# A change to a kernel

A Trainium2 kernel in raw Bass. Each change is traced through the code before it is run; then its result is given, and at the end why.

## The inputs

From the reference program:

~~~python
D_MODEL = 1024
BATCH = 1
SEQ = 256
DEPTH = 2
CHUNK = 64
HEAD_DIM = 64
SSM_WIDTH = D_MODEL // 4
ATT_WIDTH = (D_MODEL - SSM_WIDTH) // 2
RET_WIDTH = D_MODEL - SSM_WIDTH - ATT_WIDTH
ATT_HEADS = ATT_WIDTH // HEAD_DIM
RET_HEADS = RET_WIDTH // HEAD_DIM
IN_COLS = 3 * ATT_WIDTH + 4 * RET_WIDTH + SSM_WIDTH
ATT_LEFT_CHUNKS = 8
ATT_BAND = (ATT_LEFT_CHUNKS + 1) * CHUNK
REL_CLIP = 256
ROPE_BASE = 10000.0
SSM_GROUP = 16
SSM_GROUPS = SSM_WIDTH // SSM_GROUP
SSM_STATE = 64
PEER_HEADS = 8
PEER_TOPK = 16
PEER_NKEYS = 128
PEER_QDIM = 256
PEER_N = PEER_NKEYS * PEER_NKEYS
PEER_BLOCK = 128
EPS = 1e-6
kernel_name = 'hybrid_streaming_encoder_block'
~~~

The reference program's inputs, by name, type and shape:

~~~text
x: float32 [1, 256, 1024]
c: float32 [1, 1024]
w_ada: float32 [2, 1024, 6144]
b_ada: float32 [2, 6144]
norm_mix: float32 [2, 1024]
norm_ffn: float32 [2, 1024]
w_in: float32 [2, 1024, 2944]
rel_bias: float32 [2, 6, 513]
ssm_lambda_re: float32 [2, 16, 64]
ssm_lambda_im: float32 [2, 16, 64]
ssm_log_dt: float32 [2, 16]
ssm_b_re: float32 [2, 16, 64, 16]
ssm_b_im: float32 [2, 16, 64, 16]
ssm_c_re: float32 [2, 16, 16, 64]
ssm_c_im: float32 [2, 16, 16, 64]
ssm_d: float32 [2, 256]
w_glu: float32 [2, 256, 512]
merge_gain: float32 [2, 1024]
w_out: float32 [2, 1024, 1024]
peer_w_q: float32 [2, 1024, 2048]
peer_subkeys: float32 [2, 8, 2, 128, 128]
peer_u: float32 [2, 16384, 1024]
peer_v: float32 [2, 16384, 1024]
final_norm: float32 [1024]
~~~

## The kernel

This version passes the check below. Parts that the changes do not touch are left out, as marked.

~~~python
import math
from contextlib import ExitStack
import numpy as np
import concourse.bass as bass
from concourse import mybir
F32 = mybir.dt.float32
F32R = mybir.dt.float32r
U32 = mybir.dt.uint32
BF16 = mybir.dt.bfloat16
ALU = mybir.AluOpType
ACT = mybir.ActivationFunctionType
AX = mybir.AxisListType
P = 128
L = 2
D = 1024
T = 256
KT = D // P
# ... lines 18 to 27 left out
IN_TILES = IN_COLS // P
# ... lines 29 to 48 left out
NM = NE - AHEAD
# ... lines 50 to 60 left out
def trunk(nc, xT, c, cols, fcol, w_ada, w_in, w_out, w_q, w_glu, rel_bias, b_re, b_im, c_re, c_im,
          subkeys, u_tab, v_tab, ident_c, iota_c, decay_c, rope_c, perm_c, mask_c, outT):
    ctx = ExitStack()
    with ctx:
# ... lines 65 to 67 left out
        def sem(name):
            return ctx.enter_context(nc.semaphore(name))
# ... lines 70 to 94 left out
        MT = at("merged_T", 21504, [P, KT, T])
        MTH = at("merged_T_hi", 10240, [P, KT, T], F32R)
        MTL = at("merged_T_lo", 12544, [P, KT, T], F32R)
# ... lines 98 to 146 left out
        RING = at("weight_ring", 34816, [P, 4, D])
# ... lines 148 to 153 left out
        RAWG = (at("u_ahead_even", 43008, [P, KT, P]), RING[:, 3, :].rearrange("p (k n) -> p k n", n=P))
# ... lines 155 to 160 left out
        KEPT = nc.dram_tensor("gelu_kept", (L, P, AHEAD, T), F32, kind="Internal").ap()
# ... lines 162 to 165 left out
        WQH = at("w_q_hi", 38912, [P, 3, KT, P], F32R)
        WQL = at("w_q_lo", 41984, [P, 3, KT, P], F32R)
# ... lines 168 to 177 left out
        COLS = at("cols", 52480, [P, L, C_ALL])
# ... lines 179 to 192 left out
        PS = ctx.enter_context(nc.psum_tensor("ps", [P, 8, 512], F32))
# ... lines 194 to 244 left out
        ssm_a = sem("ssm_angle_in")
        ssm_s = sem("ssm_sine_out")
        bt_done = sem("b_masked")
        bu_mm = sem("bu_product")
        bu_ev = sem("bu_taken")
        xs_done = sem("states_done")
        cf_done = sem("cf_done")
        sy_mm = sem("ssm_y_product")
        sy_in = sem("ssm_y_sum")
        sy_gelu = sem("ssm_gelu_done")
        glu_mm = sem("glu_product")
        glu_gate = sem("glu_gate_done")
        merged = sem("merged_done")
        mt_mm = sem("merged_transposed")
        mt_ev = sem("merged_T_taken")
        wo_mm = sem("w_out_product")
# ... lines 261 to 266 stand in the diff
        ks_ev = sem("key_scores_taken")
        gate_in = sem("gate_shifted")
        gate_exp = sem("gate_exp")
        gates_ready = sem("gates_ready")
        pickt_mm = sem("picks_transposed")
        pickt = sem("picks_T_taken")
        onehot = sem("gate_onehots_done")
        in_ssm = sem("in_ssm_tables")
        ident_ready = sem("ident_bf16_ready")
        wq_hi = sem("w_q_hi_done")
        wq_split = sem("w_q_split")
        f_done = sem("ssm_factors_done")
        act_step = sem("scalar_step")
        pool_step = sem("gpsimd_step")
        glu_read = sem("glu_taken")
        rot_read = sem("rotation_product_taken")
# ... lines 283 to 310 left out
        h32_done = sem("h_fp32_done")
        ahead_mm = sem("ahead_scores")
        ahead_gelu = sem("ahead_gelu_done")
        ahead_prod = sem("ahead_gated_product")
        ahead_hi = sem("ahead_gated_hi_done")
        ahead_split = sem("ahead_gated_split")
        acc_half = sem("first_tokens_summed")
        acc_ev = sem("mixed_first_tokens_taken")
        acc_ev1 = sem("mixed_last_tokens_taken")
        acc_mm = sem("mixed_transposed")
        NSTREAM = IN_TILES + KT + 16
        assert NSTREAM % 4 == 3
        def ring_pos(l, n):
            full, slot = (NSTREAM + 1) // 4 + NM // 2, n % 4
            return slot, 16 * (l * full - (l if slot == 3 else 0) + n // 4 + 1)
        def expert_pos(l, v, b):
# ... lines 327 to 334 stand in the diff
            return in_ahead[a % A_RING], 16 * (l * len(range(a % A_RING, A_TOP, A_RING)) + a // A_RING + 1)
        def ahead_summed(l, a):
            place = AHEAD_PLACE[a]
            return ahead_low[place], 16 * (l * AHEAD_PLACE.count(place) + AHEAD_PLACE[:a + 1].count(place))
        TILE_IN, TILE_OUT, TILE_Q = 0, IN_TILES, IN_TILES + KT
        IN_ORDER = [21, 22, 9, 10, 11, 12, 13, 14, 0, 1, 2, 3, 4, 5, 6, 7, 8, 15, 16, 17, 18, 19, 20]
        ADA_BEHIND = [16 + min(8, 2 * max(0, n - 3)) for n in range(15)] + [26, 28, 30, 32, 32, 32, 32, 32, 32, 40]
        N_PROJ = 20
        MT_ORDER = MT_FIRST + MT_LAST
        W_OUT_AT = [14, 15, 0, 1, 2, 3, 4, 5]
        block = ctx.enter_context(nc.Block())
        @block.sync
        def _(sp):
            for l in range(L):
                def ada(m):
                    if m >= 8:
                        sp.wait_ge(ada_used, m - 7)
                    sp.dma_start(ADA[:, m % 8, :], w_ada[0, m * P:(m + 1) * P, :]).then_inc(in_ada[m % 8], 16)
                def stream(n):
                    slot, value = ring_pos(l, n)
                    if n >= 4:
                        m = n - 4
                        if m < TILE_OUT:
                            g, a = divmod(m - 14, 3)
                            if m < 14:
                                sp.wait_ge(proj_mm, l * N_PROJ + m + 1)
                            elif a < 2:
                                sp.wait_ge(wide_mm, l * 6 + 2 * g + a + 1)
# ... lines 363 to 370 stand in the diff
                            sp.wait_ge(wq_split, l * 16 + m - TILE_Q + 1)
                    if n < TILE_OUT:
                        src = w_in[l, IN_ORDER[n]]
                    elif n < TILE_Q:
                        src = w_out[l, n - TILE_OUT]
                    else:
                        src = w_q[l, n - TILE_Q]
                    sp.dma_start(RING[:, slot, :], src).then_inc(in_ring[slot], 16)
                if l == 0:
                    sp.dma_start(COLS[:, :, :], cols).then_inc(in_cols, 16)
                    sp.dma_start(IOTA[:, :], iota_c).then_inc(in_iota, 16)
                    sp.dma_start(CB[:, :], bass.AP(c.tensor, 0, [[0, P], [1, D]])).then_inc(in_c, 16)
                    for m in range(4):
                        ada(m)
                    sp.dma_start(X[:, :, :], xT.rearrange("(k p) t -> p k t", p=P)).then_inc(in_x, 16)
                    sp.dma_start(IDENT[:, :], ident_c).then_inc(in_const, 16)
                    sp.dma_start(FCOL[:, :], fcol).then_inc(in_small, 16)
                    sp.dma_start(MASK[:, :], mask_c).then_inc(in_small, 16)
                    for m in range(4, 16):
                        ada(m)
# ... lines 391 to 408 left out
                sp.dma_start(MT[:, 0, 0:P], perm_c).then_inc(in_perm, 16)
# ... lines 410 to 413 left out
                for n in range(4, NSTREAM):
# ... lines 415 to 418 left out
                    while l == 0 and m < ADA_BEHIND[min(n, len(ADA_BEHIND) - 1)]:
                        ada(m)
# ... lines 421 to 426 left out
                for v in (0, 1):
                    for e in (0, 1):
                        slot, _ = expert_pos(l, v, e)
                        last = NSTREAM - 1 - (NSTREAM - 1 - slot) % 4
                        if slot == 3:
                            break
                        sp.wait_ge(wq_split, l * 16 + last - TILE_Q + 1)
                        sp.dma_start(RING[:, slot, :], (v_tab if v else u_tab)[l, e]).then_inc(in_ring[slot], 16)
                sp.wait_ge(wq_split, l * 16 + 13)
# ... lines 436 to 442 left out
                for i in range(A_GATE):
# ... lines 444 to 446 left out
                    elif i % 2:
                        sp.dma_start(RING[:, 3, :], v_tab[l, 1]).then_inc(in_ring[3], 16)
                    sp.wait_ge(ahead_gelu, l * AHEAD + A_TOP + i + 1)
                    sp.dma_start(KEPT[l, :, A_TOP + i, :], GEG[:, i % 4, :]).then_inc(kept_late[i % 4], 16)
                def expert_tile(e, b):
                    sp.wait_ge(u_split, e + (l * NM + 1))
                    sp.dma_start(RING[:, b, :], u_tab[l, e + 2]).then_inc(in_ring[b], 16)
                    sp.wait_ge(v_split, e + (l * NE + 1))
                    sp.dma_start(RING[:, 2 + b, :], v_tab[l, e + 2]).then_inc(in_ring[2 + b], 16)
# ... lines 456 to 501 left out
            for half in range(2):
                k = half * KT // 2
                sp.wait_ge(normed, 2 * L * KT + k + KT // 2)
# ... lines 505 to 508 left out
        def _(pe):
            mm = nc.tensor.matmul
            def keep_clock(n, count):
                for _ in range(count):
                    mm(PS[:, 7 if n % 2 else 3, 0:P], IDENT[:, :], IDENT[:, :], start=True, stop=True)
            def sum_squares(n, ks=range(KT)):
                pe.wait_ge(ones_ready, n // 2 + 1)
                bank = 4 * (n % 2)
                for k in ks:
                    if n % 2 and k == KT - 2:
                        keep_clock(n, 4)
                    elif n and n % 2 == 0:
# ... lines 521 to 525 left out
                if k == KT - 1:
# ... lines 527 to 532 left out
                    if n < 2 * L:
                        keep_clock(n, 6 if n else 10)
            for l in range(L):
# ... lines 536 to 538 left out
                def tile(n):
                    slot, value = ring_pos(l, n)
                    if n not in loaded:
                        pe.wait_ge(in_ring[slot], value)
                        loaded.add(n)
                    return RING[:, slot, :].rearrange("p (k n) -> p k n", n=P)
# ... lines 545 to 604 left out
                for a in range(6):
                    last = mm(ps[:, a * T:(a + 1) * T], MT[:, 0, 0:P], QK[:, a, :], start=True, stop=True)
# ... lines 607 to 652 left out
                last.then_inc(ry_mm, 1)
                for h in range(NH):
                    mm(PS[:, 2, h * HD:(h + 1) * HD], PT[:, h, :], VA[:, 0, h * HD:(h + 1) * HD], start=True, stop=True)
                for h in range(NH):
                    o = PS[:, 3, h * HD:(h + 1) * HD]
                    mm(o, PT[:, 6 + 2 * h, :], VA[:, 0, h * HD:(h + 1) * HD], start=True, stop=False)
                    last = mm(o, PT[:, 7 + 2 * h, :], VA[:, 1, h * HD:(h + 1) * HD], start=False, stop=True)
                last.then_inc(ao_mm, 1)
                project_wide([21, 22])
                for part, ks in enumerate((MT_FIRST, MT_LAST)):
                    pe.wait_ge(merged, 2 * l + part + 1)
                    for k in ks:
                        for t in range(TT):
                            o = MT_AT[k] + t * P
                            last = nc.tensor.transpose(ps[:, o:o + P], MERGED[:, t, k * P:(k + 1) * P], IDENT[:, :])
                    last.then_inc(mt_mm, 1)
# ... lines 669 to 689 stand in the diff
                                last = mm(out, lo[:, k, :], MTH[:, k, :], start=False, stop=(i == KT - 1))
                    else:
                        w = tile(TILE_OUT + d)
                        for i, k in enumerate(MT_ORDER):
                            if d == 0:
                                pe.wait_ge(mt_ev, l * KT + i + 1)
                            last = mm(ps[:, o:o + T], w[:, k, :], MT[:, k, :], start=(i == 0), stop=(i == KT - 1))
                    last.then_inc(wo_mm, 1)
                    if d == KT - 2:
                        sum_squares(2 * l + 1, range(4))
                sum_squares(2 * l + 1, range(4, KT))
                pe.wait_ge(in_sub, 16 * (l + 1))
                def key_scores(n):
                    g = l * 16 + n
                    pe.wait_ge(q_ev, g + 1)
                    if n >= 2:
                        pe.wait_ge(ks_ev, g - 1)
                    for t in range(TT):
                        last = mm(PS[:, 6 + n % 2, t * P:(t + 1) * P], QT[:, n % 2, t * P:(t + 1) * P],
                                  SUBT[:, n, :], start=True, stop=True)
                    last.then_inc(ks_mm, 1)
                def ahead(a):
                    pe.wait_ge(*ahead_summed(l, a))
                    if a >= 2:
                        pe.wait_ge(ahead_gelu, l * AHEAD + a - 1)
                    hi, lo, out = UAH[AHEAD_PLACE[a]], UAL[AHEAD_PLACE[a]], PS[:, 2 + a % 2, 0:T]
                    for k in range(KT):
                        mm(out, hi[:, k, :], HH[:, k, :], start=(k == 0), stop=False)
                        mm(out, hi[:, k, :], HL[:, k, :], start=False, stop=False)
# ... lines 719 to 725 stand in the diff
                for n in range(16):
                    if n == 0:
                        pe.wait_ge(wq_split, l * 16 + 2)
                        for k in range(KT):
                            pe.wait_ge(h_split, l * KT + k + 1)
                            for b in range(2):
                                last = query(b, k)
                                if k == KT - 1:
                                    last.then_inc(q_mm, 1)
                    elif n >= 2:
                        pe.wait_ge(wq_split, l * 16 + n + 1)
                        pe.wait_ge(q_ev, l * 16 + n - 1)
                        for k in range(KT):
                            last = query(n, k)
                        last.then_inc(q_mm, 1)
                    if n:
# ... lines 742 to 847 left out
            sum_squares(2 * L)
        @block.gpsimd
        def _(pool):
            nc.gpsimd.memset(ZERO4[:, :], 0.0).then_inc(zeros_ready, 1)
            pool.wait_ge(zeros_ready, 1)
            gp = nc.gpsimd
# ... lines 854 to 858 left out
            for l in range(L):
                pool.wait_ge(in_small, 32)
                pool.wait_ge(in_ssm, 80 * (l + 1))
                for n, bt in enumerate((BTRE, BTIM)):
                    for half in range(2):
                        last = gp.tensor_scalar(bt[:, :, half * STATES:(half + 1) * STATES], BRAW[:, n, :, :],
# ... lines 865 to 868 left out
                gp.memset(CFRE[:, :, :], 0.0)
                gp.memset(CFIM[:, :, :], 0.0)
                gp.tensor_tensor(CTMP[:, 0, :, :], CRAW[:, 0, :, :], bc(13), ALU.mult)
                gp.tensor_tensor(CTMP[:, 1, :, :], CRAW[:, 1, :, :], bc(14), ALU.mult)
                gp.tensor_tensor(CTMP[:, 2, :, :], CRAW[:, 0, :, :], bc(14), ALU.mult)
                step(gp.tensor_tensor(CTMP[:, 3, :, :], CRAW[:, 1, :, :], bc(13), ALU.mult))
                gp.tensor_tensor(CTMP[:, 0, :, :], CTMP[:, 0, :, :], CTMP[:, 1, :, :], ALU.subtract)
                step(gp.tensor_tensor(CTMP[:, 2, :, :], CTMP[:, 2, :, :], CTMP[:, 3, :, :], ALU.add))
                for n, (cf, sign) in enumerate(((CFRE, 1.0), (CFIM, -1.0))):
                    for g in range(2):
                        rows = slice(g * STATES, (g + 1) * STATES)
                        last = gp.tensor_scalar(cf[rows, :, GCH * g:GCH * (g + 1)], CTMP[rows, 2 * n, :, :], sign, None, ALU.mult)
                last.then_inc(cf_done, 1)
                def add_raw(a):
                    pool.wait_ge(ahead_cut, l * A_TOP + a + 1)
                    place = AHEAD_PLACE[a]
                    gp.dma_start(UAL[place][:, :, :], u_tab[l, NM + a].rearrange("p (k n) -> p k n", n=P),
                                 accum_op=ALU.add).then_inc(ahead_low[place], 16)
# ... lines 887 to 894 stand in the diff
                    add_raw(a)
                def copy_keys(b, tok):
                    nc.gpsimd.tensor_tensor(KEY4[:, b, 0:4], SELT[:, 1, bass.ds(tok, 4)], ZERO4[:, :], ALU.add).then_inc(key_copied, 1)
                def key_onehots(b):
                    for q in range(4):
                        last = nc.gpsimd.tensor_scalar(OHB[:, POOL_GROUPS[b] % 4, q, :], IOTA[:, 0:P], KEY4[:, b, q:q + 1], None,
                                                       ALU.is_equal)
                    last.then_inc(key_onehot, 1)
                done = l * 8 * KB
                pool.wait_ge(pickt, l + 1)
                copy_keys(0, 0)
                for b in range(KB):
                    pool.wait_ge(key_copied, done + b + 1)
                    if POOL_GROUPS[b] >= 4:
                        pool.wait_ge(w_mm, l * 64 + POOL_GROUPS[b] - 3)
# ... lines 910 to 920 left out
                            pool.wait_ge(key_onehot, i * KB + (done + 1))
                            copy_keys(0, i * 32 + 32)
                        else:
                            pool.wait_ge(key_onehot, i * KB + (done + b + 2 - KB))
                            copy_keys(b + 1, i * 32 + 4 * POOL_GROUPS[b + 1])
                        key_onehots(b)
                for b in range(KB):
                    pool.wait_ge(key_copied, done + 7 * KB + b + 1)
                    pool.wait_ge(w_mm, l * 64 + 53 + POOL_GROUPS[b])
                    if b < KB - 1:
                        pool.wait_ge(key_onehot, done + 7 * KB + b + 2 - KB)
                        copy_keys(b + 1, 7 * 32 + 4 * POOL_GROUPS[b + 1])
                    key_onehots(b)
        @block.scalar
        def _(act):
# ... lines 936 to 958 stand in the diff
                        if n % 2 and k == 6:
                            w_q_high(n // 2, 1)
                        act.wait_ge(x_ready, (n - 1) * KT + k + 1)
                    fn(SQ[:, k, :], X[:, k, :], ACT.Square).then_inc(squared, 1)
                act.wait_ge(var_done, n + 1)
                fn(RS[:, :], RS[:, :], ACT.Sqrt).then_inc(std_done, 1)
            def shift(n, which):
                for k in range(KT):
                    act.wait_ge(normed, n * KT + k + 1)
                    fn(HT[:, k, :], HT[:, k, :], ACT.Identity, bias=MODS[n // 2][:, which, k:k + 1]).then_inc(h_done, 1)
            for l in range(L):
                def ssm_exp(l, n):
                    if n:
                        act.wait_ge(ssm_e, l + 1)
                        fn(SV[:, 2, :], SV[:, 1, :], ACT.Exp).then_inc(ssm_x, 1)
# ... lines 974 to 979 left out
                def trig(l, u, step):
# ... lines 981 to 984 left out
                    elif step == 1:
                        act.wait_ge(act_step, 4 * l + 2 * u + 1)
                        fn(sin[:, :, :], sin[:, :, :], ACT.Sin)
                    elif step == 2:
                        fn(cos[:, :, :], cos[:, :, :], ACT.Square).then_inc(act_step, 1)
                    else:
                        act.wait_ge(act_step, 4 * l + 2 * u + 2)
                        fn(cos[:, :, :], cos[:, :, :], ACT.Copy, scale=-2.0, bias=1.0).then_inc(ssm_s, 1)
# ... lines 993 to 1007 left out
                def taken(j):
                    o, scale = place[j]
                    act.wait_ge(proj_mm, l * N_PROJ + j + 1)
                    if scale is None:
                        for parity in range(2):
                            last = fn(o[:, parity, :], PS[:, 5 + j % 3, 0:T], ACT.Copy, scale=MASK[:, 6 + parity:7 + parity])
                        last.then_inc(proj_ev, 1)
                    else:
                        fn(o, PS[:, 5 + j % 3, 0:o.shape[-1]], ACT.Copy).then_inc(proj_ev, 1)
# ... lines 1017 to 1019 left out
                    for step in range(4):
                        trig(0, 1, step)
                for j in range(5, 13):
                    taken(j)
                act.wait_ge(sy_in, l + 1)
                fn(YG[:, :, :], YG[:, :, :], ACT.Gelu_apprx_tanh).then_inc(sy_gelu, 1)
                taken(13)
                act.wait_ge(glu_mm, l + 1)
                fn(ZG[:, :, :], PS[:, 3:5, SW:2 * SW], ACT.Sigmoid).then_inc(glu_gate, 1)
                for j in range(14, 16):
                    taken(j)
                act.wait_ge(att_sub, l + 1)
                fn(SAB[:, :], SAB[:, :], ACT.Exp).then_inc(att_exp, 1)
                taken(16)
                taken(17)
                act.wait_ge(pt_mm, l + 1)
# ... lines 1036 to 1042 stand in the diff
                fn(RMS[:, :], RMS[:, :], ACT.Sqrt).then_inc(mstd, 1)
                for j in range(18, N_PROJ):
                    act.wait_ge(proj_mm, l * N_PROJ + j + 1)
                    fn(GR[:, j - 18, :], PS[:, 5 + j % 3, 0:AW], ACT.Silu).then_inc(proj_ev, 1)
                for part, ks in enumerate((MT_FIRST, MT_LAST)):
                    act.wait_ge(mt_mm, 2 * l + part + 1)
                    for k in ks:
# ... lines 1050 to 1058 stand in the diff
                    fn(HH[:, k, :], HT[:, k, :], ACT.Identity, bias=MODS[l][:, SH2, k:k + 1]).then_inc(h_hi, 1)
                w_q_high(l, 2)
                def cut_ahead(a):
                    place = AHEAD_PLACE[a]
                    act.wait_ge(*ahead_loaded(l, a))
                    if place >= 4:
                        act.wait_ge(q_mm, l * 16 + 16)
                    elif a >= 4:
                        before = max(b for b in range(a) if AHEAD_PLACE[b] == place)
                        act.wait_ge(ahead_mm, l * AHEAD + before + 1)
                    if a and a + 2 < A_TOP:
                        act.wait_ge(ahead_cut, l * A_TOP + a)
                        nc.scalar.dma_start(RAWU[(a + 2) % A_RING][:, :, :], u_tab[l, NM + a + 2].rearrange(
                            "p (k n) -> p k n", n=P)).then_inc(in_ahead[(a + 2) % A_RING], 16)
                    fn(UAH[place][:, :, :], RAWU[a % A_RING][:, :, :], ACT.Copy)
                    fn(UAL[place][:, :, :], RAWU[a % A_RING][:, :, :], ACT.Copy, scale=-1.0).then_inc(ahead_cut, 1)
# ... lines 1075 to 1077 left out
                for n in range(16):
# ... lines 1079 to 1081 left out
                    fn(QT[:, n % 2, :], PS[:, 4 + n % 2, 0:T], ACT.Copy).then_inc(q_ev, 1)
                    if n + 3 < 16:
                        w_q_high(l, n + 3)
# ... lines 1085 to 1101 left out
                fn(SELT[:, :, :].rearrange("p a (t k) -> p a t k", t=TT), PS[:, 0:TT, 0:3 * P].rearrange("p t (a k) -> p a t k", a=3),
                   ACT.Copy).then_inc(pickt, 1)
                def apply_gates(c, i, tok):
                    act.wait_ge(onehot, l * 64 + i * 8 + c + 1)
                    for q in range(4):
                        last = fn(OHA[:, c % 4, q, :], OHA[:, c % 4, q, :], ACT.Copy, scale=SELT[:, 2, tok + q:tok + q + 1])
                    last.then_inc(onehot_gated, 1)
                def gates(c, i, tok):
                    act.wait_ge(w_mm, l * 64 + i * 8 + c + 1)
                    fn(WT[:, :, tok:tok + 4], PS[:, c % 4, :].rearrange("p (t i) -> p i t", t=4), ACT.Copy).then_inc(w_ev, 1)
# ... lines 1112 to 1129 left out
                def u_high(e, b, i):
                    slot, n = expert_pos(l, 0, b)
                    act.wait_ge(in_ring[slot], i * 16 + n * 16)
                    return fn(UH[:, b, :, :], RING[:, slot, :].rearrange("p (k n) -> p k n", n=P), ACT.Copy).then_inc(u_hi, 1)
                def v_high(e, b, i):
                    slot, n = expert_pos(l, 1, b)
                    act.wait_ge(in_ring[slot], i * 16 + n * 16)
                    return fn(VH[:, b, :], RING[:, slot, :], ACT.Copy).then_inc(v_hi, 1)
                def gelu(e, b):
                    act.wait_ge(s_mm, e + 1)
                    fn(GE[:, b, :], PS[:, 4 + b, T:2 * T], ACT.Copy).then_inc(s_low, 1)
# ... lines 1141 to 1167 left out
                for t in range(AHEAD):
                    act.wait_ge(in_tail[t % TAIL_RING], 16 * (len(range(t % TAIL_RING, AHEAD, TAIL_RING)) * l + t // TAIL_RING + 1))
                    act.wait_ge(v_used, l * NE + NM + t - 1)
                    fn(VH[:, t % 2, :], RAWV[t % TAIL_RING][:, :], ACT.Copy).then_inc(v_hi, 1)
                    if l < L - 1:
                        if t in (0, 1):
                            ssm_exp(l + 1, t)
                        elif t == 2:
                            ssm_sine(l + 1)
                        elif 9 <= t < 13:
                            trig(l + 1, 0, t - 9)
                        elif 15 <= t < 19:
                            trig(l + 1, 1, t - 15)
                act.wait_ge(acc_half, l + 1)
                fn(ACC[:, 0, :], ps[:, 0:D], ACT.Copy).then_inc(acc_ev, 1)
                act.wait_ge(v_used, l * NE + NE)
                fn(ACC[:, 1, 512:D], ps[:, D + 512:2 * D], ACT.Copy).then_inc(acc_ev1, 1)
            norm(2 * L)
        @block.vector
        def _(dve):
# ... lines 1188 to 1193 left out
            def rms(n):
                dve.wait_ge(sumsq, n + 1)
                bank = 4 * (n % 2)
                v.tensor_scalar(RS[:, :], PS[:, bank:bank + TT, 0], 1.0 / D, EPS, ALU.mult, ALU.add).then_inc(var_done, 1)
                if n == 0:
                    dve.wait_ge(in_const, 16)
                dve.wait_ge(std_done, n + 1)
                link(v.reciprocal(RS[:, :], RS[:, :]))
                for t in range(TT):
                    last = v.tensor_scalar(DIAG[:, t, :], IDENT[:, :], RS[:, t:t + 1], None, ALU.mult)
                last.then_inc(diag_done, 1)
# ... lines 1205 to 1215 left out
            def wrap(out, x, k, step):
                if step == 0:
                    link(v.tensor_scalar(k, x, 1.0 / (2 * math.pi), ROUND, ALU.mult, ALU.add))
                elif step == 1:
                    link(v.tensor_scalar(k, k, ROUND, None, ALU.subtract))
                elif step == 2:
                    link(v.scalar_tensor_tensor(out, k, -TWO_PI_HI, x, ALU.mult, ALU.add))
                elif step == 3:
# ... lines 1224 to 1226 left out
            def top16(rows, taken=None):
# ... lines 1228 to 1232 left out
                for half in range(2):
# ... lines 1234 to 1241 left out
                    if half == 0:
                        for r, (src, rest, vals, _) in enumerate(rows):
# ... lines 1244 to 1252 left out
            for l in range(L):
# ... lines 1254 to 1270 left out
                def ssm_factors(l, part):
                    lre, lim = (COLS[:, l, o:o + ST] for o in (C_LRE, C_LIM))
                    sv = lambda n: SV[:, n, :]
                    if part == 0:
# ... lines 1275 to 1278 left out
                        link(v.tensor_tensor(sv(8), sv(8), sv(2), ALU.mult))
                        link(v.tensor_scalar(sv(8), sv(8), 1.0, None, ALU.subtract))
                        link(v.tensor_tensor(sv(9), sv(6), sv(2), ALU.mult))
                    elif part == 1:
                        link(v.tensor_tensor(sv(10), lre, lre, ALU.mult))
                        link(v.tensor_tensor(sv(11), lim, lim, ALU.mult))
                        link(v.tensor_tensor(sv(10), sv(10), sv(11), ALU.add))
                        link(v.reciprocal(sv(10), sv(10)))
                        link(v.tensor_tensor(sv(11), sv(8), lre, ALU.mult))
                        link(v.tensor_tensor(sv(12), sv(9), lim, ALU.mult))
                    else:
                        link(v.tensor_tensor(sv(11), sv(11), sv(12), ALU.add))
                        link(v.tensor_tensor(sv(13), sv(11), sv(10), ALU.mult))
                        link(v.tensor_tensor(sv(11), sv(9), lre, ALU.mult))
                        link(v.tensor_tensor(sv(12), sv(8), lim, ALU.mult))
                        link(v.tensor_tensor(sv(11), sv(11), sv(12), ALU.subtract))
# ... lines 1295 to 1302 stand in the diff
                    dve.wait_ge(ada_used, (i + 1) * 8)
                    v.tensor_tensor(MODS[0][:, i, :], ADA8[:, :], COLS[:, 0, i * 8:i * 8 + 8], ALU.add).then_inc(mod_done, 1)
                    dve.wait_ge(mod_done, i + 1)
                if l == 0:
                    dve.wait_ge(in_cols, 16)
                    ssm_angle(0)
                    for step in range(6):
# ... lines 1310 to 1316 stand in the diff
                                            ALU.add, ALU.mult))
                norm(2 * l, AMP)
                if l == 0:
                    v.tensor_copy(IDENTB[:, :], IDENT[:, :]).then_inc(ident_ready, 1)
                    for part in range(3):
                        ssm_factors(0, part)
                    for step in range(6):
                        angles(0, 1, step)
                for u in range(2):
                    COS, SIN = TRIG[l][u]
                    dve.wait_ge(ssm_s, 3 * l + 2 + u)
                    dve.wait_ge(bu_mm, 2 * l + u + 1)
                    bre = PS[:, 0:4, 0:T]
                    bim = PS[:, 0:4, T:2 * T]
                    if u:
                        dve.wait_ge(sy_mm, 2 * l + 1)
# ... lines 1333 to 1337 left out
                    v.tensor_tensor(ZIM[:, :, :], TA[:, :, :], TB[:, :, :], ALU.subtract).then_inc(bu_ev, 1)
# ... lines 1339 to 1348 left out
                    v.tensor_tensor(ZRE[:, :, :], TA[:, :, :], TB[:, :, :], ALU.subtract)
# ... lines 1350 to 1373 left out
                if l == 0:
                    ada(2)
# ... lines 1376 to 1380 left out
                v.memset(SA[0:CHUNK, :, CHUNK:P], NEG)
                link(v.memset(SB[0:CHUNK, :, T - CHUNK:T], NEG))
                v.reduce_max(SM[:, 0, 0:NH], SA[:, :, :], AX.X).then_inc(att_in, 1)
                link(v.reduce_max(SM[:, 0, NH:12], SB[:, :, :], AX.X))
                v.tensor_tensor(SA[:, :, :], SA[:, :, :], SM[:, 0, 0:NH].unsqueeze(2).to_broadcast([P, NH, P]), ALU.subtract)
                v.tensor_tensor(SB[:, :, :], SB[:, :, :], SM[:, 0, NH:12].unsqueeze(2).to_broadcast([P, NH, T]),
                                ALU.subtract).then_inc(att_sub, 1)
                dve.wait_ge(ret_mm, l + 1)
                v.tensor_tensor(SR0[:, :, :], ps[:, 0:1536].rearrange("p (h t) -> p h t", h=NH), DEC0[:, :, :], ALU.mult)
                v.tensor_tensor(SR1[:, :, :], ps[:, 1536:2304].rearrange("p (h t) -> p h t", h=NH), DEC1[:, :, :],
                                ALU.mult).then_inc(ret_in, 1)
                dve.wait_ge(att_exp, l + 1)
                v.reduce_sum(SM[:, 1, 0:NH], SA[:, :, :], AX.X)
                link(v.reduce_sum(SM[:, 1, NH:12], SB[:, :, :], AX.X))
                link(v.reciprocal(SM[:, 1, :], SM[:, 1, :]))
# ... lines 1396 to 1405 stand in the diff
                yr = YR[:, :, :].rearrange("p t (h e) -> p (t h) e", e=HD)
                dve.wait_ge(ry_mm, l + 1)
                link(v.tensor_copy(YR[:, :, :], PS[:, 0:2, 0:AW]))
                link(v.reduce_sum(SM[:, 2, :], yr, AX.X))
                link(v.tensor_scalar(SM[:, 2, :], SM[:, 2, :], -1.0 / HD, None, ALU.mult))
                link(v.tensor_tensor(yr, yr, SM[:, 2, :].unsqueeze(2).to_broadcast([P, 12, HD]), ALU.add))
                link(v.tensor_tensor(YSQ, yr, yr, ALU.mult))
                link(v.reduce_sum(SM[:, 3, :], YSQ, AX.X))
                v.tensor_scalar(SM[:, 3, :], SM[:, 3, :], 1.0 / HD, EPS, ALU.mult, ALU.add).then_inc(mvar, 1)
                dve.wait_ge(ao_mm, l + 1)
                for t in range(TT):
                    last = v.tensor_tensor(MERGED[:, t, 0:AW].rearrange("p (h e) -> p h e", e=HD),
                                           PS[:, 2 + t, 0:AW].rearrange("p (h e) -> p h e", e=HD),
                                           SM[:, 1, t * NH:(t + 1) * NH].unsqueeze(2).to_broadcast([P, NH, HD]), ALU.mult)
                link(last)
                for t in range(TT):
                    link(v.tensor_tensor_reduce(out=SCR[:, 0:AW], in0=MERGED[:, t, 0:AW], in1=MERGED[:, t, 0:AW],
                                                scale=1.0, scalar=0.0, op0=ALU.mult, op1=ALU.add,
                                                accum_out=RMS[:, t:t + 1]))
                v.tensor_scalar(RMS[:, 2:4], RMS[:, 2:4], 1.0 / SW, EPS, ALU.mult, ALU.add)
                v.tensor_scalar(RMS[:, 0:2], RMS[:, 0:2], 1.0 / AW, EPS, ALU.mult, ALU.add).then_inc(mvar, 1)
                dve.wait_ge(mstd, 2 * l + 1)
                link(v.reciprocal(SM[:, 3, :], SM[:, 3, :]))
                dve.wait_ge(mstd, 2 * l + 2)
                link(v.reciprocal(RMS[:, :], RMS[:, :]))
                for t in range(TT):
                    v.tensor_scalar(MERGED[:, t, 2 * AW:D], ZG[:, t, :], RMS[:, 2 + t:3 + t], None, ALU.mult)
                    last = v.tensor_scalar(MERGED[:, t, 0:AW], MERGED[:, t, 0:AW], RMS[:, t:t + 1], None, ALU.mult)
                last.then_inc(merged, 1)
                link(v.tensor_tensor(yr, yr, SM[:, 3, :].unsqueeze(2).to_broadcast([P, 12, HD]), ALU.mult))
# ... lines 1436 to 1442 stand in the diff
                    for i, k in enumerate(MT_ORDER):
                        dve.wait_ge(mt_ev, l * KT + (2, 2, 4, 4, 5, 7, 7, 8)[i])
                        last = v.scalar_tensor_tensor(MTL[:, k, :], ps[:, MT_AT[k]:MT_AT[k] + T],
                                                      COLS[:, l, C_GAIN + k:C_GAIN + k + 1], MTH[:, k, :].bitcast(F32),
# ... lines 1447 to 1453 stand in the diff
                    v.scalar_tensor_tensor(X[:, d, :], ps[:, W_OUT_AT[d] * T:(W_OUT_AT[d] + 1) * T], MODS[l][:, G1, d:d + 1], X[:, d, :],
                                           ALU.mult, ALU.add).then_inc(x_ready, 1)
                dve.wait_ge(x_ready, (2 * l + 1) * KT)
                rms(2 * l + 1)
                def h_low(k):
                    dve.wait_ge(h_hi, l * KT + k + 1)
                    v.scalar_tensor_tensor(HL[:, k, :], HT[:, k, :], MODS[l][:, SH2, k:k + 1], HH[:, k, :].bitcast(F32), ALU.add,
                                           ALU.subtract).then_inc(h_split, 1)
                norm(2 * l + 1, AMP, h_low)
                def pairs(m):
                    h, t = m // 2, m % 2
                    cand = CAND[:, t, :, :]
                    for i0, i1, w, o in PAIRS:
                        shape = [P, i1 - i0, w]
                        last = v.tensor_tensor(cand[:, 0, o:o + (i1 - i0) * w].rearrange("p (i j) -> p i j", j=w),
# ... lines 1469 to 1488 left out
                for t in range(TT):
                    last = v.tensor_tensor(gate[:, t], BEST[:, t, :, :], BEST[:, t, :, 0:1].to_broadcast([P, PH, TOPK]), ALU.subtract)
# ... lines 1491 to 1495 left out
                link(v.tensor_scalar(past, pos, 64.0, 0.0, ALU.subtract, ALU.max))
                v.tensor_copy(row, past)
                link(v.tensor_tensor(col, pos, past, ALU.subtract))
# ... lines 1499 to 1543 left out
                def u_low(e, b):
                    dve.wait_ge(u_hi, e + 1)
                    v.tensor_tensor(UL[:, b, :, :], RING[:, b, :].rearrange("p (k n) -> p k n", n=P),
                                    UH[:, b, :, :].bitcast(F32), ALU.subtract).then_inc(u_split, 1)
                def v_low(e, b):
                    dve.wait_ge(v_hi, e + (l * AHEAD + 1))
                    v.tensor_tensor(VL[:, b, :], RING[:, 2 + b, :], VH[:, b, :].bitcast(F32), ALU.subtract).then_inc(v_split, 1)
                def gated(e, b, i, first=False):
# ... lines 1552 to 1562 left out
                    v.tensor_tensor(GL[:, :], G32[:, :], GH[:, :].bitcast(F32), ALU.subtract).then_inc(g_ready, 1)
# ... lines 1564 to 1575 left out
                def gate_ahead(t):
# ... lines 1577 to 1580 left out
                    v.tensor_tensor(GLA[:, t, :], GER[:, t, :], GHA[:, t, :].bitcast(F32), ALU.subtract).then_inc(ahead_split, 1)
# ... lines 1582 to 1593 left out
                if l == L - 1:
# ... lines 1595 to 1617 left out
                for t in range(AHEAD):
                    dve.wait_ge(v_hi, l * NE + NM + t + 1)
                    v.tensor_tensor(VL[:, t % 2, :], RAWV[t % TAIL_RING][:, :], VH[:, t % 2, :].bitcast(F32), ALU.subtract).then_inc(v_split, 1)
                    if l < L - 1:
                        if t == 1:
                            ssm_angle(l + 1)
                        elif 3 <= t < 9:
                            angles(l + 1, 0, t - 3)
                        elif 9 <= t < 15:
                            angles(l + 1, 1, t - 9)
                        elif 15 <= t < 18:
# ... lines 1629 to 1638 left out
            rms(2 * L)
            norm(2 * L, FCOL)
# ... lines 1641 to 1659 left out
def _layout(i):
    col = lambda a: a.reshape(L, -1, P).transpose(0, 2, 1)
    wtile = lambda w: w.reshape(L, KT, P, -1, P).transpose(0, 3, 2, 1, 4).reshape(L, -1, P, D)
# ... lines 1663 to 1665 left out
    bt = lambda b: b.transpose(0, 1, 3, 2).reshape(L, 2, P, STATES).transpose(0, 2, 1, 3)
    ct = lambda c: c.reshape(L, ST, 2, GCH, STATES).transpose(0, 2, 4, 1, 3).reshape(L, P, ST, GCH)
    return dict(
# ... lines 1669 to 1672 left out
        subkeys=i["peer_subkeys"].reshape(L, 16 * NK, P).transpose(0, 2, 1),
        u_tab=i["peer_u"].reshape(L, NE, P, KT, P).transpose(0, 1, 4, 3, 2).reshape(L, NE, P, D),
        v_tab=i["peer_v"].reshape(L, NE, P, D))
# ... lines 1676 to 1692 left out
~~~

## The check

Each version is built for the chip and then run in the instruction-level simulator with its race detector on. The run must end, and the outputs must be finite and agree with the reference within bounds. A version can fail by a data race, a semaphore race, a deadlock, NaN or inf, wrong values, a read of memory that it has not written, or a refusal by the build. The simulator fills memory that was never written with NaN and refuses most reads of bytes that still belong to an earlier tile. The race detector takes semaphore waits and drains, with what follows from them, as order. Queue order serves between TensorE's matmuls and transposes, except in the row-tile case below; on another engine it does not order a compute instruction's write after an earlier compute instruction's read, whatever the distance. It also counts as data races, when nothing orders them, two engines on one PSUM bank and 32-partition quadrant, reads included; two matmuls from different row tiles of one tiling mode into one bank and quadrant; and two Pool instructions in which different Q7 cores both read or both write the same 16 partitions, the cores being counted from each operand's start partition. A wait on an engine's compute instruction covers its earlier compute instructions. Most reads of SBUF or PSUM bytes last written under another tensor's name are refused, padding included.

## Change 1, to the kernel above

~~~diff
--- before.py
+++ after.py
@@ -261,6 +261,7 @@
         wo_hi = sem("w_out_hi_done")
         wo_split = sem("w_out_split")
         mt_low = sem("merged_T_low_done")
+        mt_hi = sem("first_merged_T_hi_done")
         q_mm = sem("query_product")
         q_ev = sem("query_taken")
         ks_mm = sem("key_scores_product")
@@ -327,8 +328,11 @@
             full, slot = (NSTREAM + 1) // 4 + NM // 2, 2 * v + b
             n = (NSTREAM + 1) // 4 - (1 if slot == 3 else 0)
             return slot, l * full - (l if slot == 3 else 0) + n + 1
-        def wq_place(l, n):
-            return (n + (KT if l == L - 1 else 0)) % 3
+        SPLIT_FROM = (3, 0)
+        def wq_place(n):
+            return (KT + n) % 3
+        def split_count(l, d):
+            return sum(KT - SPLIT_FROM[i] for i in range(l)) + d - SPLIT_FROM[l] + 1
         LATE_STORES = [len(range(i, A_GATE, 4)) for i in range(4)]
         AHEAD_PLACE = (0, 1, 2, 3, 0, 1, 2, 3, 4, 5, 0, 1, 2)
         def ahead_loaded(l, a):
@@ -363,8 +367,8 @@
                             else:
                                 sp.wait_ge(proj_mm, l * N_PROJ + 16 + 2 * g)
                         elif m < TILE_Q:
-                            if l == L - 1:
-                                sp.wait_ge(wo_split, m - TILE_OUT + 1)
+                            if m - TILE_OUT >= SPLIT_FROM[l]:
+                                sp.wait_ge(wo_split, split_count(l, m - TILE_OUT))
                             else:
                                 sp.wait_ge(wo_mm, l * KT + m - TILE_OUT + 1)
                         else:
@@ -669,21 +673,23 @@
                 for d in range(KT):
                     o = W_OUT_AT[d] * T
                     out = ps[:, o:o + T]
-                    if l == L - 1:
+                    if d >= SPLIT_FROM[l]:
                         hi, lo = WQH[:, d % 3, :, :], WQL[:, d % 3, :, :]
                         if d == 0:
-                            pe.wait_ge(wo_hi, 1)
+                            pe.wait_ge(wo_hi, split_count(l, 0))
                             for i, k in enumerate(MT_ORDER):
                                 pe.wait_ge(mt_ev, l * KT + i + 1)
                                 mm(out, hi[:, k, :], MTH[:, k, :], start=(i == 0), stop=False)
-                            pe.wait_ge(wo_split, 1)
+                            pe.wait_ge(wo_split, split_count(l, 0))
                             for k in MT_ORDER:
                                 mm(out, lo[:, k, :], MTH[:, k, :], start=False, stop=False)
-                            pe.wait_ge(mt_low, 1)
+                            pe.wait_ge(mt_low, l + 1)
                             for i, k in enumerate(MT_ORDER):
                                 last = mm(out, hi[:, k, :], MTL[:, k, :], start=False, stop=(i == KT - 1))
                         else:
-                            pe.wait_ge(wo_split, d + 1)
+                            if d == SPLIT_FROM[l]:
+                                pe.wait_ge(mt_low, l + 1)
+                            pe.wait_ge(wo_split, split_count(l, d))
                             for i, k in enumerate(MT_ORDER):
                                 mm(out, hi[:, k, :], MTH[:, k, :], start=(i == 0), stop=False)
                                 mm(out, hi[:, k, :], MTL[:, k, :], start=False, stop=False)
@@ -719,7 +725,7 @@
                         last = mm(out, lo[:, k, :], HH[:, k, :], start=False, stop=(k == KT - 1))
                     last.then_inc(ahead_mm, 1)
                 def query(n, k):
-                    b, out = wq_place(l, n), PS[:, 4 + n % 2, 0:T]
+                    b, out = wq_place(n), PS[:, 4 + n % 2, 0:T]
                     mm(out, WQH[:, b, k, :], HH[:, k, :], start=(k == 0), stop=False)
                     mm(out, WQH[:, b, k, :], HL[:, k, :], start=False, stop=False)
                     return mm(out, WQL[:, b, k, :], HH[:, k, :], start=False, stop=(k == KT - 1))
@@ -887,8 +893,8 @@
                 for n in range(16):
                     slot, _ = ring_pos(l, TILE_Q + n)
                     pool.wait_ge(wq_hi, l * 16 + n + 1)
-                    gp.tensor_tensor(WQL[:, wq_place(l, n), :, :], RING[:, slot, :].rearrange("p (k n) -> p k n", n=P),
-                                     WQH[:, wq_place(l, n), :, :].bitcast(F32), ALU.subtract).then_inc(wq_split, 1)
+                    gp.tensor_tensor(WQL[:, wq_place(n), :, :], RING[:, slot, :].rearrange("p (k n) -> p k n", n=P),
+                                     WQH[:, wq_place(n), :, :].bitcast(F32), ALU.subtract).then_inc(wq_split, 1)
                     if n - 3 in CUT_AT:
                         add_raw(CUT_AT.index(n - 3))
                 for a in range(7, A_TOP):
@@ -936,23 +942,23 @@
             fn = nc.scalar.activation
             def w_q_high(l, n):
                 slot, value = ring_pos(l, TILE_Q + n)
-                if l == L - 1 and n < 3:
+                if n < 3:
                     act.wait_ge(wo_mm, l * KT + 6 + n)
                 act.wait_ge(in_ring[slot], value)
-                fn(WQH[:, wq_place(l, n), :, :], RING[:, slot, :].rearrange("p (k n) -> p k n", n=P), ACT.Copy).then_inc(wq_hi, 1)
-            def w_out_high(d):
-                slot, value = ring_pos(L - 1, TILE_OUT + d)
-                if d >= 3:
-                    act.wait_ge(wo_mm, (L - 1) * KT + d - 2)
+                fn(WQH[:, wq_place(n), :, :], RING[:, slot, :].rearrange("p (k n) -> p k n", n=P), ACT.Copy).then_inc(wq_hi, 1)
+            def w_out_high(l, d):
+                slot, value = ring_pos(l, TILE_OUT + d)
+                if d >= SPLIT_FROM[l] + 3:
+                    act.wait_ge(wo_mm, l * KT + d - 2)
                 act.wait_ge(in_ring[slot], value)
                 fn(WQH[:, d % 3, :, :], RING[:, slot, :].rearrange("p (k n) -> p k n", n=P), ACT.Copy).then_inc(wo_hi, 1)
             def norm(n):
                 for k in range(KT):
-                    if n == 2 * L - 1 and k % 2 == 0:
-                        for d in range(3 + k, min(5 + k, KT)):
-                            w_out_high(d)
+                    if n % 2 and k % 2 == 0:
+                        for d in (((3, 4, 5), (6,), (7,), ()), ((3, 4), (5, 6), (7,), ()))[n // 2][k // 2]:
+                            w_out_high(n // 2, d)
                         if k == 4:
-                            w_q_high(L - 1, 0)
+                            w_q_high(n // 2, 0)
                     if n == 0:
                         act.wait_ge(in_x, 16)
                     else:
@@ -1036,7 +1042,7 @@
                 fn(PT[:, :, :], ps[:, 0:18 * P].rearrange("p (n k) -> p n k", k=P), ACT.Copy).then_inc(pt_ev, 1)
                 if l == L - 1:
                     for d in range(2):
-                        w_out_high(d)
+                        w_out_high(l, d)
                 act.wait_ge(mvar, 2 * l + 1)
                 fn(SM[:, 3, :], SM[:, 3, :], ACT.Sqrt).then_inc(mstd, 1)
                 act.wait_ge(mvar, 2 * l + 2)
@@ -1050,9 +1056,10 @@
                         fn((MTH if l == L - 1 else MT)[:, k, :], ps[:, MT_AT[k]:MT_AT[k] + T], ACT.Copy,
                            scale=COLS[:, l, C_GAIN + k:C_GAIN + k + 1]).then_inc(mt_ev, 1)
                 if l == L - 1:
-                    w_out_high(2)
+                    w_out_high(l, 2)
                 else:
-                    w_q_high(l, 0)
+                    act.wait_ge(mt_ev, (l + 1) * KT)
+                    fn(MTH[:, :, :], MT[:, :, :], ACT.Copy).then_inc(mt_hi, 1)
                 norm(2 * l + 1)
                 for k in range(KT):
                     act.wait_ge(normed, (2 * l + 1) * KT + k + 1)
@@ -1295,8 +1302,8 @@
                         v.tensor_tensor(sv(14), sv(11), sv(10), ALU.mult).then_inc(f_done, 1)
                 def ada(i, between=None):
                     for j in range(8):
-                        if between and j == 4:
-                            between(0)
+                        if between and j in between:
+                            between[j]()
                         dve.wait_ge(in_ada[j], (i + 1) * 16)
                         v.tensor_tensor_reduce(out=ADA[:, j, :], in0=ADA[:, j, :], in1=CB[:, :], scale=1.0, scalar=0.0,
                                                op0=ALU.mult, op1=ALU.add, accum_out=ADA8[:, j:j + 1]).then_inc(ada_used, 1)
@@ -1310,7 +1317,7 @@
                         angles(0, 0, step)
                     dve.wait_ge(cond_done, 1)
                     ada(0)
-                    ada(1, rms)
+                    ada(1, {4: lambda: rms(0)})
                 else:
                     rms(2 * l)
                 link(v.scalar_tensor_tensor(AMP[:, :], MODS[l][:, SC1, :], 1.0, COLS[:, l, C_NMIX:C_NMIX + KT],
@@ -1396,10 +1403,17 @@
                 if l == 0:
                     ada(3)
                 def w_out_low(d):
-                    slot, _ = ring_pos(L - 1, TILE_OUT + d)
-                    dve.wait_ge(wo_hi, d + 1)
+                    slot, _ = ring_pos(l, TILE_OUT + d)
+                    dve.wait_ge(wo_hi, split_count(l, d))
                     v.tensor_tensor(WQL[:, d % 3, :, :], RING[:, slot, :].rearrange("p (k n) -> p k n", n=P),
                                     WQH[:, d % 3, :, :].bitcast(F32), ALU.subtract).then_inc(wo_split, 1)
+                def merged_low():
+                    dve.wait_ge(mt_hi, 1)
+                    v.tensor_tensor(MTL[:, :, :], MT[:, :, :], MTH[:, :, :].bitcast(F32), ALU.subtract).then_inc(mt_low, 1)
+                    w_out_low(3)
+                def first_lows():
+                    w_out_low(4)
+                    w_out_low(5)
                 if l == L - 1:
                     for d in range(2):
                         w_out_low(d)
@@ -1436,7 +1450,7 @@
                 dve.wait_ge(proj_ev, (l + 1) * N_PROJ)
                 v.tensor_tensor(MERGED[:, :, AW:2 * AW], YR[:, :, :], GR[:, :, :], ALU.mult).then_inc(merged, 1)
                 if l == 0:
-                    ada(4)
+                    ada(4, {4: merged_low, 6: first_lows})
                 link(v.scalar_tensor_tensor(AMP[:, :], MODS[l][:, SC2, :], 1.0, COLS[:, l, C_NFFN:C_NFFN + KT],
                                             ALU.add, ALU.mult))
                 if l == L - 1:
@@ -1447,7 +1461,11 @@
                                                       ALU.mult, ALU.subtract)
                     last.then_inc(mt_low, 1)
                 for d in range(KT):
-                    if l == L - 1 and d in (0, 2, 4):
+                    if l == 0 and d == 2:
+                        w_out_low(6)
+                    elif l == 0 and d == 4:
+                        w_out_low(7)
+                    elif l == L - 1 and d in (0, 2, 4):
                         for e in ((2, 3, 4), (5, 6), (7,))[d // 2]:
                             w_out_low(e)
                     dve.wait_ge(wo_mm, l * KT + d // 2 * 2 + 2)
~~~

### Trace

1. The diff, in order.
- Semaphores: adds `mt_hi`.
- Helpers: `SPLIT_FROM = (3, 0)`; `wq_place(n)` becomes `(8 + n) % 3` in both layers; `split_count` numbers `wo_hi`/`wo_split`.
- Sync: in layer 0, ring reuse behind output tiles d >= 3 waits on `wo_split`.
- PE: layer 0 takes the split path for d = 3..7, waiting on `mt_low` and `wo_split`; `query` uses the new place.
- Pool: `WQL` place index.
- Scalar: `w_q_high`, `w_out_high(l, d)`, the table in `norm`, and a new copy `MT` to `MTH` in layer 0.
- Vector: `ada` takes a dict of callbacks; `merged_low` and `first_lows` run inside `ada(4)`; `w_out_low(6)` and `(7)` run in the residual loop.

2. Counts. `split_count(0, d) = d - 2`, so d = 3..7 gives 1..5. `split_count(1, d) = 5 + d + 1`, so d = 0..7 gives 6..13. The layer 0 calls to `w_out_high` come in order 3,4,5 (k=0), 6 (k=2), 7 (k=4); layer 1 runs 0,1,2 and then 3,4 / 5,6 / 7. Scalar alone raises `wo_hi` and Vector alone raises `wo_split`, in matching order 3; 4,5; 6; 7. `mt_low` is raised once per layer and waited at `l + 1`. `mt_hi` has one increment and one wait. No value can be met by another increment.

3. Does `ada(4)` stall for ever? Both `merged` increments of layer 0 precede it. PE transposes on `merged`; Scalar evicts eight tiles, waits `mt_ev` 8, writes `MTH` and raises `mt_hi`. At j = 4 Vector needs `mt_hi` 1 and then `wo_hi` 1 for tile 26 (slot 2). `stream(26)` looks at m = 22: divmod(8, 3) = (2, 2), so it waits `proj_mm` 20, which is already needed for the gates. It arrives without Vector's help.

4. At j = 6, tiles 27 and 28 (d = 4, 5) are needed. `stream(27)` waits `wo_mm` 1 and `stream(28)` waits `wo_mm` 2. PE's d = 0 and 1 use the unsplit branch, needing `mt_ev` 1..8 and tiles 23 and 24, not Vector's remaining `ada` work. Scalar's `w_out_high` for d = 3, 4, 5 has no `wo_mm` wait, because `d >= 6` is false. The ADA tiles 32..39 come from `ADA_BEHIND[24] = 40`, so they are queued by the iteration n = 24, before `stream(27)`; their last wait is `ada_used` 32, which `ada(3)` supplies. Vector gets through.

5. The middle of the residual loop. PE d = 3 needs `mt_low` 1 and `wo_split` 1, both from j = 4. Vector d = 0, 1 waits `wo_mm` 2 and raises `x_ready` 2. Scalar at k = 2 calls `w_out_high(0, 6)`: `wo_mm` 4 is d = 3 finished; tile 29 waits only `wo_mm` 3. Vector at d = 2 needs `wo_hi` 4, which that call raises without first needing `x_ready` 3. This does not close a circle.

6. The end. Scalar at k = 4 calls `w_out_high(0, 7)`: `wo_mm` 5 needs `wo_split` 2, and tile 30 needs `wo_split` 1. Then `w_q_high(0, 0)` waits `wo_mm` 6, for which PE needs `wo_split` 3, and tile 31, which needs `wo_split` 2. All were produced in `ada(4)`. Vector d = 4 needs `wo_hi` 5, raised before Scalar waits on `x_ready` 5. PE d = 6 needs `wo_split` 4 (Vector at d = 2), and its four sums of squares need only `x_ready` 4. At k = 6 `w_q_high(0, 1)` waits `wo_mm` 7 and tile 32, behind `wo_split` 3; Vector's d = 6 waits `wo_mm` 8, for which `wo_split` 5 was raised at d = 4. `w_q_high(0, 2)` waits `wo_mm` 8 and tile 33, behind `wo_split` 4. The loop drains.

7. Is a `WQH`/`WQL` slot overwritten while PE reads it? d = 6 takes slot 0 after d = 3: `wo_mm` 4 guards it. d = 7 takes slot 1 after d = 4: `wo_mm` 5. Query tile 0 takes slot 2 after d = 5: `wo_mm` 6; tile 1 takes slot 0 after d = 6: 7; tile 2 takes slot 1 after d = 7: 8. Vector's and Pool's low writes follow `wo_hi`/`wq_hi`, which carry those waits. Every handover is ordered. Query tiles from 3 on keep distance three, so the rotation itself adds no conflict.

8. Ring reads. Scalar waits on `in_ring`, Vector then reads after `wo_hi`, and sync reloads after `wo_split`, which covers both. d < 3 is released by `wo_mm` after PE read the raw tile. Each release is by the last reader.

9. New `MTH`/`MTL` accesses. Scalar writes all of `MTH` after `mt_ev` 8; Vector writes all of `MTL` from `MT` and `MTH` after `mt_hi`; PE first reads them at d = 3 after `mt_low` 1, which carries `mt_hi`. `MT` gets the extra Scalar and Vector reads; these are before `mt_low`, hence before `wo_mm` 4 and any later rewriter waiting on that product. Offsets in words: `MTH` 10240..12288, `MTL` 12544..14592, `MT` 21504..23552; no mutual overlap.

10. Could an older tenant of 10240..14592 or of 38912..45056 be alive in layer 0? Tenants used in both layers are dead at this point, since layer 1 writes these ranges at the same stage or earlier, behind `mt_mm` and `merged`. Tenants of layer 0 alone, such as `ADA` and `CB`, have their placements left out. No printed line puts them there.

11. `RAWG` starts at 43008, which is `WQL` slot 1. With the new places its last query tile in layer 0 is n = 14 ((8+14) % 3 = 1) instead of 13. Layer 1 already used that place in the passing kernel. The sync waits for the load are partly left out; those printed are written alike for both layers.

12. PSUM. d = 0, 1 are in bank 7, 2, 3 in bank 0, 4, 5 in bank 1, 6, 7 in bank 2. Vector reads a pair only after both products (`wo_mm` 2, 4, 6, 8). `merged_low` reads SBUF only, so it meets no bank. The filler matmuls in bank 7 follow the squares of later tiles, hence Vector's read of d = 0, 1.

13. hi·MTH + hi·MTL + lo·MTH with one start and one stop per d gives the product less the small lo·MTL term, as layer 1 already does. F32R operands are paired as in layer 1, and all new operands are in SBUF from partition 0. `ada(1, {4: lambda: rms(0)})` makes the same call as `between(0)`. Nothing is refused on the printed lines.

14. Forecast: the change should run to its end with right values. The riskiest new access is Vector's wait on ring tiles inside `ada(4)`, closed by PE's d = 0, 1 staying on the unsplit branch; after it comes PE's `MTL` read, closed by `pe.wait_ge(mt_low, l + 1)`. The remaining doubt is the unseen placement of the layer 0 buffers.

Verdict before the run: it passes the check (chance of passing: 82 in 100).

### Result

The version passed the check.

## Why change 1 passed

A near version deadlocked:

~~~text
DeadlockException: Deadlock detected!
simulate(): machine quiescent with 55 timeline(s) still parked — deadlock:
  core 0 I-1902: parked on SemWait { wait: SyncWait { sync_type: semaphore, id: 176, ant_name: Some("w_out_split"), wait_mode: sem_ge_imm, wait_value: Some(3), wait_reg: None }, receive_overhead_ns: 29 }
  core 0 I-1917: parked on 
~~~

From that version to this one:

~~~diff
--- before.py
+++ after.py
@@ -956,5 +956,5 @@
                 for k in range(KT):
                     if n % 2 and k % 2 == 0:
-                        for d in range(3 + k, min(5 + k, KT)):
+                        for d in (((3, 4, 5), (6,), (7,), ()), ((3, 4), (5, 6), (7,), ()))[n // 2][k // 2]:
                             w_out_high(n // 2, d)
                         if k == 4:
~~~

The place where this could most easily have broken is `first_lows`, called at j = 6 of `ada(4, {4: merged_low, 6: first_lows})`. Its `w_out_low(5)` waits `wo_hi` for `split_count(0, 5)` = 3, and Vector raises the first `x_ready` of this norm only after `ada(4)`, in the residual loop. Scalar must therefore raise `wo_hi` three times before its own `act.wait_ge(x_ready, (n - 1) * KT + k + 1)` at k = 0. The first row of the new table, `(3, 4, 5), (6,), (7,), ()`, does so.

The near version used `range(3 + k, min(5 + k, KT))`: 3, 4 at k = 0 and 5, 6 at k = 2. Scalar then parks on `x_ready` 1 with `wo_hi` at 2, while Vector waits for `wo_hi` 3 before it can raise `x_ready`. `wo_split` stops at 2, which fits the message's wait on `w_out_split` for 3; that waiter is likely PE at d = 5 or sync behind that tile. The Scalar and Vector waits are read from the code, since the excerpt does not print them.

The rule comes from the code: each engine runs its own waits in program order, so a signal needed early must stand before the wait that depends on it. Layer 1 keeps (3, 4), (5, 6), (7,), because there `w_out_low(5)` stands in the residual loop at d = 2.

On a chip. No chip run of this version is shown, and a pass in the simulator leaves that open.

The trace in hindsight. The forecast was right. Steps 2, 4 and 6 decided it, but step 4 closes d = 3, 4, 5 by the missing `wo_mm` wait and never names the `x_ready` 1 wait that all three must precede; step 14 credits only the unsplit d = 0, 1. One step is false. Step 10 says layer 1 writes these ranges "behind `mt_mm` and `merged`": Scalar's `w_out_high(l, 0)` and `(l, 1)` stand after the `PT` copy, before both `mvar` waits, hence ahead of `merged`. The other counts stand. Steps 9, 10, 11 and 12 lean on left-out lines for the later rewriter of `MT`, buffer tenants, the `RAWG` load and the filler's waits; the pass settles these doubts for the checker only.

To carry over. When a change makes one engine wait, before its main loop, on another engine's prefetch, list the producer's calls in program order and check that every one needed stands before the producer's first wait on that loop's output.
